# A change to a kernel

A Trainium2 kernel in raw Bass. Each change is traced through the code before it is run; then its result is given, and at the end why.

## The inputs

From the reference program:

~~~python
D_MODEL = 1024
BATCH = 1
SEQ = 256
DEPTH = 1
N_META = 16
EPS = 1e-6
MLA_HEADS = 8
Q_LORA = 384
KV_LORA = 256
QK_NOPE = 64
QK_ROPE = 32
V_DIM = 64
ROPE_BASE = 10000.0
Q_BLOCK = 128
LRU_WIDTH = D_MODEL
LRU_BLOCKS = 8
LRU_BW = LRU_WIDTH // LRU_BLOCKS
CONV_WIDTH = 4
LRU_C = 8.0
N_EXPERTS = 32
TOP_K = 4
D_FF = D_MODEL
SWIGLU_ALPHA = 1.702
SWIGLU_LIMIT = 7.0
EXPERT_BLOCK = 128
OFF_CQ = 0
OFF_CKV = OFF_CQ + Q_LORA
OFF_KR = OFF_CKV + KV_LORA
OFF_RX = OFF_KR + QK_ROPE
OFF_RG = OFF_RX + LRU_WIDTH
OFF_GATE = OFF_RG + LRU_WIDTH
D_IN = OFF_GATE + 2 * D_MODEL
kernel_name = 'hybrid_mla_rglru_moe_meta'
_drawn_inputs = setup_inputs
def setup_inputs(seed: int = 0) -> dict:
    key = jax.random.key(seed)
    ks = jax.random.split(key, 32)
    f32 = jnp.float32
    def nrm(k, shape, scale):
        return jax.random.normal(k, shape, f32) * scale
    def gain(k, shape):
        return 1.0 + 0.01 * jax.random.normal(k, shape, f32)
    L = DEPTH
    a0 = jax.random.uniform(ks[13], (L, LRU_WIDTH), f32, 0.9, 0.999)
    return {
        'x': nrm(ks[0], (BATCH, SEQ, D_MODEL), 1.0),
        'meta_tokens': nrm(ks[1], (N_META, D_MODEL), 1.0),
        'norm_mix_g': gain(ks[2], (L, D_MODEL)),
        'w_in': nrm(ks[3], (L, D_MODEL, D_IN), D_MODEL ** -0.5),
        'b_gate': nrm(ks[4], (L, 2 * D_MODEL), 0.02),
        'q_norm_g': gain(ks[5], (L, Q_LORA)),
        'w_uq': nrm(ks[6], (L, Q_LORA, MLA_HEADS * (QK_NOPE + QK_ROPE)), Q_LORA ** -0.5),
        'kv_norm_g': gain(ks[7], (L, KV_LORA)),
        'w_ukv': nrm(ks[8], (L, KV_LORA, MLA_HEADS * (QK_NOPE + V_DIM)), KV_LORA ** -0.5),
        'w_ao': nrm(ks[9], (L, MLA_HEADS * V_DIM, D_MODEL), (MLA_HEADS * V_DIM) ** -0.5),
        'conv_w': nrm(ks[10], (L, CONV_WIDTH, LRU_WIDTH), CONV_WIDTH ** -0.5),
        'conv_b': nrm(ks[11], (L, LRU_WIDTH), 0.02),
        'w_rg_a': nrm(ks[12], (L, LRU_BLOCKS, LRU_BW, LRU_BW), LRU_BW ** -0.5),
        'b_rg_a': nrm(ks[14], (L, LRU_WIDTH), 0.02),
        'w_rg_x': nrm(ks[15], (L, LRU_BLOCKS, LRU_BW, LRU_BW), LRU_BW ** -0.5),
        'b_rg_x': nrm(ks[16], (L, LRU_WIDTH), 0.02),
        'rg_lambda': jnp.log(a0) - jnp.log1p(-a0),
        'w_ro': nrm(ks[17], (L, LRU_WIDTH, D_MODEL), LRU_WIDTH ** -0.5),
        'w_out': nrm(ks[18], (L, D_MODEL, D_MODEL), D_MODEL ** -0.5),
        'norm_ffn_g': gain(ks[19], (L, D_MODEL)),
        'w_router': nrm(ks[20], (L, D_MODEL, N_EXPERTS), D_MODEL ** -0.5),
        'b_router': nrm(ks[21], (L, N_EXPERTS), 0.01),
        'w_up': nrm(ks[22], (L, N_EXPERTS, D_MODEL, 2 * D_FF), D_MODEL ** -0.5),
        'b_up': nrm(ks[23], (L, N_EXPERTS, 2 * D_FF), 0.02),
        'w_down': nrm(ks[24], (L, N_EXPERTS, D_FF, D_MODEL), D_FF ** -0.5),
        'b_down': nrm(ks[25], (L, N_EXPERTS, D_MODEL), 0.02),
        'norm_final_g': gain(ks[26], (D_MODEL,)),
    }
def setup_inputs(seed=0):
    import zlib
    import numpy as np
    out = dict(_drawn_inputs(seed))
    spreads = {}
    factors = {'b_gate': 3.245,
     'q_norm_g': 4.503,
     'kv_norm_g': 3.686,
     'b_rg_a': 33.802,
     'b_rg_x': 13.977,
     'b_up': 5.218,
     'b_down': 20.99,
     'norm_final_g': 176.431,
     'conv_b': 3.084,
     'norm_ffn_g': 3.097,
     'b_router': 4.33}
    for name, (base, spread) in spreads.items():
        noise = np.random.default_rng([zlib.crc32(name.encode()), seed]).standard_normal(out[name].shape)
        drawn = base * np.exp(spread * noise) if base else spread * noise
        out[name] = __import__('jax').numpy.asarray(drawn.astype(out[name].dtype))
    for name, factor in factors.items():
        out[name] = (out[name] * factor).astype(out[name].dtype)
    return out
~~~

## The kernel

This version passes the check below. Parts that the changes do not touch are left out, as marked.

~~~python
import math
from contextlib import ExitStack
import numpy as np
import concourse.bass as bass
from concourse import mybir
F32 = mybir.dt.float32
I32 = mybir.dt.int32
ALU = mybir.AluOpType
ACT = mybir.ActivationFunctionType
AX_X = mybir.AxisListType.X
P = 128
D = 1024
# ... lines 13 to 23 left out
E = 32
TOP_K = 4
# ... lines 26 to 33 left out
KT = D // P
QT = Q_LORA // P
KVT = KV_LORA // P
TT = SEQ // P
# ... lines 38 to 40 left out
KEYS_AT = (slice(0, KEYS0), slice(KEYS0, KEYS))
# ... lines 42 to 44 left out
SLOT = 2048
CAP = 64
BLOCKS = SEQ // CAP
UNROLL = 4
# ... lines 49 to 56 stand in the diff
            ("conv_b", 8), ("b_rg_a", 8), ("b_rg_x", 8), ("rg_lambda", 8), ("norm_ffn_g", 8)]
VEC_AT = {}
_n = 0
for _name, _rows in VEC_ROWS:
    VEC_AT[_name] = _n
    _n += _rows
NVEC = _n
CA = {}
_n = 0
for _name, _w in (("ones", 128), ("ident", 128), ("mask", 272), ("rot", 32), ("cos", T), ("sin", T), ("head", 2), ("fold", 32)):
# ... lines 67 to 72 stand in the diff
    CB[_name] = (_n, _n + _w)
    _n += _w
# ... lines 75 to 88 left out
    a[:, slice(*CA["fold"])] = np.tile(np.eye(ROPE, dtype=np.float32), (P // ROPE, 1))
# ... lines 90 to 121 left out
def pack_mixer(g):
    packed = np.zeros((M0, P, SLOT), np.float32)
    for n, (kind, a, w) in enumerate(LOADS):
# ... lines 125 to 141 left out
            else:
                flat = m[:, :, a:a + w]
# ... lines 144 to 157 stand in the diff
        SPARE = 32
        work = sb("work", [P, WORK])
        ps = ctx.enter_context(nc.psum_tensor("ps", [P, 8, 512], F32))
        at = [0]
        def view(n, start=None):
            a = at[0] if start is None else start
            if start is None:
                at[0] += n
            assert a + n <= WORK, (a, n)
            return work[:, a:a + n]
# ... lines 168 to 191 left out
        S = view(2 * 2 * KEYS, gel_at + KT * SEQ + 128).rearrange("p (k c t) -> p k c t", k=2, c=2)
# ... lines 193 to 206 left out
        spread = view(P, rg_at + KT * T + T)
# ... lines 208 to 222 stand in the diff
        xeT = view(KT * P, LATE + 4736).rearrange("p (k t) -> p k t", k=KT)
        bias = view(D, LATE + 4736)
        hT = view(KT * P, LATE + 4736).rearrange("p (k t) -> p k t", k=KT)
        actT2 = view(512, LATE + 4736).rearrange("p (j t) -> p j t", j=4)
# ... lines 227 to 233 stand in the diff
        lgs = view(TT * (TOP_K + E), LATE + 6272).rearrange("p (i e) -> p i e", i=TT)
        lg = lgs[:, :, TOP_K:]
# ... lines 236 to 242 stand in the diff
        w12_22 = view(SLOT, SPARE + UNIT + SLOT).rearrange("p (k n) -> p k n", k=4)
        w21_11 = view(SLOT, SPARE + 2 * UNIT).rearrange("p (k n) -> p k n", k=4)
# ... lines 245 to 262 left out
        def quad(j):
# ... lines 264 to 273 stand in the diff
        pick_e = ca[:, late_ca + 656:late_ca + 656 + NCOL]
        flag_i = sb("flag_i", [1, 1], I32)
# ... lines 276 to 280 left out
        RING = [ring_unit(j) for j in range(6)] + [spare_unit(0), spare_unit(1), ring_unit(6), ring_unit(7),
# ... lines 282 to 289 left out
        ident = ca[:, slice(*CA["ident"])]
        ones = ca[:, slice(*CA["ones"])]
# ... lines 292 to 297 left out
        def v(name, i):
            c = VEC_AT[name] + i
            return vec[:, c:c + 1]
# ... lines 301 to 322 left out
        rs2 = col(2)
# ... lines 324 to 326 left out
        cmax = col(2)
# ... lines 328 to 333 left out
        weights_used = sem("weights_used")
        const_in, vec_in_s, x_in_s = (
            sem(n) for n in ("const_in", "vec_in_s", "x_in_s"))
        xT_in_s = [sem(f"xT_in{c}") for c in range(4)]
        head_in = [sem(f"head_in{c}") for c in range(4)]
        moe_in, bdn_in, gfin_in = (
            sem(n) for n in ("moe_in", "bdn_in", "gfin_in"))
        dve_chain = sem("dve_chain")
        softplus_in, sp_exp, hc_ready, consts_set = (
# ... lines 343 to 350 stand in the diff
        lora_std, lora_ready, krot_done, qrot_done, rope_ready = (
            sem(n) for n in ("lora_std", "lora_ready", "krot_done", "qrot_done", "rope_ready"))
# ... lines 353 to 360 left out
        branch_done, branch_read, h_half, h_sumsq = (
            sem(n) for n in ("branch_done", "branch_read", "h_half", "h_sumsq"))
        wsum_ready, msum_ready, product_done = (
# ... lines 364 to 382 stand in the diff
            sem(n) for n in ("lin_ready", "act_ready", "actT_done", "actT_ready", "y_ready"))
        turn2_done, turn2_ready, y2_ready, last_scat = (
            sem(n) for n in ("turn2_done", "turn2_ready", "y2_ready", "last_scat"))
# ... lines 386 to 405 left out
        def _(spe):
# ... lines 407 to 410 left out
            for n, (kind, a, w) in enumerate(LOADS):
# ... lines 412 to 419 left out
                used = load_width(kind, w)
# ... lines 421 to 424 left out
            def fetch(n, c):
                r = UNITS_E * (n % 2) + c
                spe.dma_start(RING[r], w_exp[n, c // 2, :, UNIT * (c % 2):UNIT * (c % 2) + UNIT]).then_inc(unit_loaded[r], 16)
            def fetch_half(n, c, h):
                r = UNITS_E * (n % 2) + c
                a = UNIT * (c % 2) + SLOT * h
# ... lines 431 to 456 stand in the diff
                    else:
                        spe.wait_ge(weights_used, used + SPAN)
# ... lines 459 to 502 left out
        def _(pe):
# ... lines 504 to 795 left out
            def turn_h(i, c):
                pe.wait_ge(h_half, ((2, 1), (3, 4))[i][c])
                for k in range(4 * c, 4 * c + 4):
# ... lines 799 to 815 stand in the diff
            product(4, m11, w12_22).then_inc(product_done, 1)
            pe.wait_ge(recT_read, 2)
            product(5, m22, w21_11).then_inc(product_done, 1)
# ... lines 819 to 832 left out
            product(2, m21_22, w11, 2, 4).then_inc(weights_used, 1)
            pe.wait_ge(msum_ready, 5)
# ... lines 835 to 872 stand in the diff
                    ins = nc.tensor.transpose(ps[:, bank, P * i:P * i + P], gpick[:, i, :], ident)
                return ins
            def scatter(i, rows, turned):
                for c in range(2):
                    ins = nc.tensor.matmul(ps[:, 4 + 2 * i + c, :], turned[CAP * c:CAP * c + CAP, i, :],
# ... lines 878 to 892 stand in the diff
            def turn_act():
# ... lines 894 to 914 left out
            def alone(n):
                landings = 1 if n < 2 else 1 + min(n, 8) // 2 + (n >= E - 2)
                def unit_of(c):
# ... lines 918 to 923 stand in the diff
                def unit_of(c):
# ... lines 925 to 927 left out
            def even(n, unit_of):
                def at_start(k):
# ... lines 930 to 944 left out
            def odd(n, unit_of):
                def between(k):
# ... lines 947 to 962 left out
                pe.wait_ge(xeT_ready, n + 3)
# ... lines 964 to 993 stand in the diff
            up_bias(1)
# ... lines 995 to 1114 left out
        def _(act):
# ... lines 1116 to 1119 left out
            act.wait_ge(softplus_in, 1)
            nc.scalar.activation(sp[:, 0:8], sp[:, 0:8], ACT.Exp, scale=-1.0).then_inc(sp_exp, 1)
# ... lines 1122 to 1128 stand in the diff
            def read(job):
                n = JOB[job]
# ... lines 1131 to 1190 left out
            def attention_exp(s):
# ... lines 1192 to 1194 left out
                for b in range(TT):
                    for c in range(2):
                        j = 4 * (s % 2) + 2 * b + c
                        rows = S[:, s % 2, c, KEYS_AT[b]]
                        ins = nc.scalar.activation(rows, rows, ACT.Exp, bias=nmx[:, j:j + 1], accum_out=sm[:, j:j + 1])
                ins.then_inc(exp_done, 1)
            def moe_loads(job):
                kind, i = job
                if kind == "ga" and i < 4:
# ... lines 1204 to 1210 stand in the diff
                    act.dma_start(brt, b_router[0:1, :].broadcast_to([P, E])).then_inc(moe_in, 16)
                if job == ("ga", 6):
                    act.dma_start(upper, cb_in[:, slice(*CB["upper"])]).then_inc(moe_in, 16)
# ... lines 1214 to 1221 left out
            def decay(p):
# ... lines 1223 to 1225 left out
                for k in range(2):
                    i = 2 * p + k
                    nc.scalar.activation(av[:, k, :], tr[:, k, :], ACT.Exp, bias=hc[:, i:i + 1], scale=hc[:, i:i + 1])
                    nc.scalar.activation(th[:, k, :], tr[:, k, :], ACT.Tanh, bias=nhc[:, i:i + 1],
                                         scale=nhc[:, i:i + 1])
# ... lines 1231 to 1254 left out
            for j in range(4):
# ... lines 1256 to 1290 stand in the diff
                for h in range(2):
# ... lines 1292 to 1308 stand in the diff
                act.wait_ge(glu_ready, n + 1)
                nc.scalar.activation(sg, hg, ACT.Sigmoid, scale=ALPHA).then_inc(sig_done, 1)
# ... lines 1311 to 1315 left out
            def odd(n):
                act.wait_ge(gpickT_done, n + 1)
                read_route(gpickT, 2).then_inc(gpickT_ready, 1)
                act.wait_ge(glu_ready, n + 1)
# ... lines 1320 to 1326 stand in the diff
            even(0)
            act.wait_ge(glu_ready, 2)
            nc.scalar.activation(sg, hg, ACT.Sigmoid, scale=ALPHA).then_inc(sig_done, 1)
            act.wait_ge(gpickT_done, 2)
            read_route(gpickT, 2).then_inc(gpickT_ready, 1)
# ... lines 1332 to 1338 stand in the diff
                for u in range(0, UNROLL, 2):
# ... lines 1340 to 1356 left out
            with act.If(over > 0):
                with act.Fori(0, BLOCKS - 1) as j:
                    with act.Fori(0, E) as e:
# ... lines 1360 to 1367 stand in the diff
                        act.wait_ge(glu_ready, n + 1)
                        nc.scalar.activation(sg, hg, ACT.Sigmoid, scale=ALPHA).then_inc(sig_done, 1)
# ... lines 1370 to 1390 left out
        def _(dve):
            chain = [0]
            def link(ins):
                chain[0] += 1
                ins.then_inc(dve_chain, 1)
                dve.wait_ge(dve_chain, chain[0])
# ... lines 1397 to 1413 left out
            V.tensor_scalar(hbg, vec[:, VEC_AT["b_gate"]:VEC_AT["b_gate"] + 16], 0.5, None, ALU.mult)
# ... lines 1415 to 1679 left out
            for i in range(KT):
# ... lines 1681 to 1687 stand in the diff
            rec_sums()
            dve.wait_ge(recT_read, 2)
# ... lines 1690 to 1694 left out
            dve.wait_ge(recT_read, 4)
# ... lines 1696 to 1704 stand in the diff
                                          ALU.is_equal, ALU.mult)
# ... lines 1706 to 1709 left out
            def logits(i):
# ... lines 1711 to 1737 stand in the diff
            add_half(0, 1, 4, 0.5)
            link(add_half(1, 1, 4, 0.5))
            dve.wait_ge(product_done, 2)
            add_half(0, 0, 5, 0.5)
            link(add_half(1, 0, 5, 0.5))
            dve.wait_ge(product_done, 3)
            add_half(0, 0, 6, 0.5)
            link(add_half(1, 1, 6, 0.5))
# ... lines 1746 to 1752 stand in the diff
            V.tensor_scalar(ss2[:, 0:1], ss2[:, 0:1], 1.0 / D, EPS, ALU.mult, ALU.add).then_inc(h_var, 1)
            dve.wait_ge(h_std, 1)
            link(V.reciprocal(rs2[:, 0:1], rs2[:, 0:1]))
# ... lines 1756 to 1784 stand in the diff
                ins = V.scalar_tensor_tensor(out=posm[:, :, E * j:E * j + w], in0=rank[:, :, 0:w], scalar=1.0,
# ... lines 1786 to 1794 left out
                    ins = V.tensor_scalar(gate[:, i, E * j:E * j + w], lg[:, i, 0:w], esum[:, i:i + 1], None, ALU.mult)
# ... lines 1796 to 1805 stand in the diff
                dve.wait_ge(weights_used, used)
                V.tensor_scalar(hg, ps[:, 0, :], LIMIT, None, ALU.min).then_inc(glu_ready, 1)
                V.tensor_scalar(hl, ps[:, 1, :], LIMIT, -LIMIT, ALU.min, ALU.max).then_inc(hidden_read, 1)
                dve.wait_ge(hidden_read, n + 1)
                V.scalar_tensor_tensor(out=hl, in0=hl, scalar=1.0, in1=hg, op0=ALU.add, op1=ALU.mult)\
                 .then_inc(lin_ready, 1)
                dve.wait_ge(lin_ready, n + 1)
                dve.wait_ge(sig_done, n + 1)
                V.tensor_tensor(hl, hl, sg, ALU.mult).then_inc(act_ready, 1)
# ... lines 1815 to 1869 left out
            V.reciprocal(rsf[:, 1:2], rsf[:, 1:2]).then_inc(f_rs, 1)
            dve.wait_ge(f_rs, 2)
# ... lines 1872 to 1878 stand in the diff
    arrays = {k: np.ascontiguousarray(np.asarray(a)) for k, a in inputs.items()}
    arrays["vec"] = np.ascontiguousarray(np.concatenate([arrays[name].reshape(rows, P) for name, rows in VEC_ROWS], axis=0).T)
# ... lines 1881 to 1886 stand in the diff
    units = np.concatenate([up.reshape(E, KT // SPAN, P, SPAN * SLOT), down.reshape(E, 4 // SPAN, P, SPAN * SLOT)],
# ... lines 1888 to 1900 left out
~~~

## The check

Each version is built for the chip and then run in the instruction-level simulator with its race detector on. The run must end, and the outputs must be finite and agree with the reference within bounds. A version can fail by a data race, a semaphore race, a deadlock, NaN or inf, wrong values, a read of memory that it has not written, or a refusal by the build. The simulator fills memory that was never written with NaN and refuses most reads of bytes that still belong to an earlier tile.

## Change 1, to the kernel above

~~~diff
--- before.py
+++ after.py
@@ -49,8 +49,8 @@
 PAIRED = (E - 12) // UNROLL
 PER_EXPERT = 12
 SPAN = 2
-HALVED = (0, 1, 2, 3, 4, 5, 10, 11)
-SECOND_HALVED = (7, 8, 9, 10, 11)
+HALVED = (0, 1, 2, 4, 5, 10, 11)
+SECOND_HALVED = (6, 7, 8, 9, 10, 11)
 UNITS_E = PER_EXPERT // SPAN
 NCOL = E * BLOCKS + UNROLL
 VEC_ROWS = [("norm_mix_g", 8), ("q_norm_g", 3), ("kv_norm_g", 2), ("b_gate", 16), ("conv_w", 32),
@@ -67,6 +67,7 @@
     CA[_name] = (_n, _n + _w)
     _n += _w
 NCA = _n
+LATE_CA = CA["mask"][0] + 656 + NCOL
 CB = {}
 _n = 0
 for _name, _w in (("upper", 128), ("slot_id", 128), ("pick", NCOL), ("block_base", NCOL)):
@@ -144,14 +145,14 @@
         packed[n, :, :load_width(kind, w)] = flat.reshape(P, -1)
     return packed
 def layer(nc, x_in, xT_in, vec_in, ca_in, cb_in, w_mix, b_gate,
-          norm_ffn_g, w_router, b_router, w_exp, b_up, b_down, norm_final_g, out):
+          w_router, b_router, w_exp, b_up, b_down, norm_final_g, out):
     with ExitStack() as ctx:
         def sb(name, shape, dt=F32):
             return ctx.enter_context(nc.sbuf_tensor(name, shape, dt))
         def sem(name):
             return ctx.enter_context(nc.semaphore(name))
         ring = sb("ring", [P, SLOTS, SLOT])
-        ca = sb("ca", [P, NCA])
+        ca = sb("ca", [P, LATE_CA + 144])
         vec = sb("vec", [P, NVEC])
         small = sb("small", [P, 160])
         WORK = 22944
@@ -208,15 +209,15 @@
         mT = view(KT * SEQ, rg_at).rearrange("p (k t) -> p k t", k=KT)
         UNIT = SPAN * SLOT
         LATE = SPARE + 4 * UNIT
-        xn2 = view(TT * D, LATE).rearrange("p (i d) -> p i d", i=TT)
-        sqx = xn2
-        gfin = xn2[:, 0, :]
+        sqx = view(TT * D, LATE).rearrange("p (i d) -> p i d", i=TT)
         X = view(TT * D, LATE + 2048).rearrange("p (i d) -> p i d", i=TT)
-        hg = view(512, LATE + 2048)
-        hl = view(512, LATE + 2560)
-        sg = view(512, LATE + 3072)
-        actT = view(512, LATE + 3584).rearrange("p (j t) -> p j t", j=4)
-        y = view(512, LATE + 3584)
+        gfin = X[:, 0, :]
+        seventh = view(SLOT, LATE)
+        hg = view(512, LATE)
+        hl = view(512, LATE + 512)
+        sg = view(512, LATE + 1024)
+        actT = view(512, LATE + 1536).rearrange("p (j t) -> p j t", j=4)
+        y = view(512, LATE + 1536)
         bup = view(512, LATE + 4096)
         sel = view(2 * CAP, LATE + 4608).rearrange("p (b t) -> p b t", b=2)
         selm = view(TT * E, LATE + 4608 + CAP).rearrange("p (i e) -> p i e", i=TT)
@@ -227,7 +228,7 @@
         gpickT = view(TT * P, LATE + 5760).rearrange("p (i t) -> p i t", i=TT)
         wr = view(KT * E, LATE + 5760).rearrange("p (k e) -> p k e", k=KT)
         rank = view(TT * E, LATE + 5760).rearrange("p (i e) -> p i e", i=TT)
-        pick = view(TT * P, LATE + 6016).rearrange("p (i u t) -> p i u t", i=TT, u=2)
+        pick = [view(P, LATE + 6016 + P * (1 - i)).rearrange("p (u t) -> p u t", u=2) for i in range(TT)]
         upper = view(P, LATE + 6016)
         logT = view(P, LATE + 6144)
         gpick = view(TT * P, LATE + 6272).rearrange("p (i t) -> p i t", i=TT)
@@ -236,7 +237,6 @@
         brt = view(E, LATE + 6344)
         block_base = view(NCOL, LATE + 6376)
         assert LATE + 6528 <= WORK
-        counts = view(E, 0)
         def weight_block(kind, a):
             return ring[:, LOAD_AT[(kind, a)] % SLOTS, :].rearrange("p (k n) -> p k n", k=4)
         w22, w21, w11, w12 = (weight_block("out", n) for n in range(4))
@@ -264,10 +264,12 @@
             i, c = QUADS[j]
             return gtok[:, i, 512 * c:512 * c + 512]
         y2 = hg
-        gpickT2 = view(TT * P, LATE + 3072).rearrange("p (i t) -> p i t", i=TT)
-        gffn = view(D, SPARE + 2 * UNIT)
-        topless = view(TT * (TOP_K + E), SPARE + 2 * UNIT + D).rearrange("p (i e) -> p i e", i=TT)
+        gpickT2 = view(TT * P, LATE + 1024).rearrange("p (i t) -> p i t", i=TT)
+        hT2 = view(KT * P, LATE).rearrange("p (k t) -> p k t", k=KT)
+        BDN = ((0, ca[:, LATE_CA:LATE_CA + 144]), (144, vec[:, 0:80]), (224, view(32, 0)))
+        g8 = vec[:, VEC_AT["norm_ffn_g"]:VEC_AT["norm_ffn_g"] + KT].rearrange("p (k a) -> p k a", a=1)
         late_ca = CA["mask"][0]
+        topless = ca[:, late_ca:late_ca + TT * (TOP_K + E)].rearrange("p (i e) -> p i e", i=TT)
         posm = ca[:, late_ca:late_ca + TT * NCOL].rearrange("p (i n) -> p i n", i=TT)
         gate = ca[:, late_ca + 264:late_ca + 264 + TT * NCOL].rearrange("p (i n) -> p i n", i=TT)
         slot_id = ca[:, late_ca + 528:late_ca + 656]
@@ -343,8 +345,8 @@
             sem(n) for n in ("softplus_in", "sp_exp", "hc_ready", "consts_set"))
         xsq_act, xsum_done, xstd_done, xn_ready = (
             sem(n) for n in ("xsq_act", "xsum_done", "xstd_done", "xn_ready"))
-        rstd_ready, rstd_done, sel0_ready, logits_read, xw_ready = (
-            sem(n) for n in ("rstd_ready", "rstd_done", "sel0_ready", "logits_read", "xw_ready"))
+        rstd_ready, rstd_done, logits_read, xw_ready = (
+            sem(n) for n in ("rstd_ready", "rstd_done", "logits_read", "xw_ready"))
         xs_read = sem("xs_read")
         proj_done, proj_read, lora_sq, lora_sum, lora_var = (
             sem(n) for n in ("proj_done", "proj_read", "lora_sq", "lora_sum", "lora_var"))
@@ -364,19 +366,21 @@
             sem(n) for n in ("wsum_ready", "msum_ready", "product_done"))
         asum_ready, token_done, token_read, gate_summed, gate_tanh = (
             sem(n) for n in ("asum_ready", "token_done", "token_read", "gate_summed", "gate_tanh"))
-        rec_ready, recT_done, recT_read, bias_in, gffn_in = (
-            sem(n) for n in ("rec_ready", "recT_done", "recT_read", "bias_in", "gffn_in"))
+        rec_ready, recT_done, recT_read = (
+            sem(n) for n in ("rec_ready", "recT_done", "recT_read"))
+        seventh_in, ahead_in = (sem(n) for n in ("seventh_in", "ahead_in"))
         wsum4_ready, osum_ready = (sem(n) for n in ("wsum4_ready", "osum_ready"))
-        h_var, h_std, xn2_ready = (
-            sem(n) for n in ("h_var", "h_std", "xn2_ready"))
+        gather_head, xeT_head = (sem(n) for n in ("gather_head", "xeT_head"))
+        h_var, h_std = (
+            sem(n) for n in ("h_var", "h_std"))
         wr_ready, hT_done, hT_ready, hT_ready2, logits_done = (
             sem(n) for n in ("wr_ready", "hT_done", "hT_ready", "hT_ready2", "logits_done"))
         mask_ready, gexp_done, pos_done, logT_done, logT_ready, gate_ready = (
             sem(n) for n in ("mask_ready", "gexp_done", "pos_done", "logT_done", "logT_ready", "gate_ready"))
         gateT_done, flag_ready, pick_ready, route_ready = (
             sem(n) for n in ("gateT_done", "flag_ready", "pick_ready", "route_ready"))
-        gather_done, xeT_ready, seeded, counts_read = (
-            sem(n) for n in ("gather_done", "xeT_ready", "seeded", "counts_read"))
+        gather_done, xeT_ready, counts_read = (
+            sem(n) for n in ("gather_done", "xeT_ready", "counts_read"))
         gpickT_done, gpickT_ready, hidden_read, glu_ready, sig_done = (
             sem(n) for n in ("gpickT_done", "gpickT_ready", "hidden_read", "glu_ready", "sig_done"))
         lin_ready, act_ready, actT_done, actT_ready, y_ready = (
@@ -431,26 +435,38 @@
                 spe.dma_start(RING[r][:, SLOT * h:SLOT * h + SLOT], w_exp[n, c // 2, :, a:a + SLOT]).then_inc(unit_loaded[r], 16)
             for c in range(6):
                 spe.wait_ge(weights_used, M0 - SLOTS + SPAN * (c + 1))
-                fetch(0, c)
+                if c == 3:
+                    fetch_half(0, 3, 0)
+                    spe.dma_start(RING[3][:, SLOT:2 * SLOT], w_exp[2, 1, :, UNIT + SLOT:UNIT + 2 * SLOT]).then_inc(ahead_in, 16)
+                else:
+                    fetch(0, c)
+                if c == 2:
+                    fetch_half(1, 0, 0)
             fetch_half(1, 5, 1)
             spe.wait_ge(recT_done, 4)
-            fetch(1, 0)
+            fetch_half(1, 0, 1)
             fetch_half(1, 1, 0)
             spe.wait_ge(product_done, 1)
             fetch_half(1, 1, 1)
+            spe.wait_ge(product_done, 2)
+            fetch_half(1, 4, 0)
             spe.wait_ge(product_done, 3)
             fetch_half(1, 5, 0)
             for h in range(4):
                 spe.wait_ge(weights_used, M0 - 4 + h + 1)
                 fetch_half(1, 2 + h // SPAN, h % SPAN)
             fetch_half(1, 4, 1)
-            spe.wait_ge(xn2_ready, TT + 1)
-            fetch_half(1, 4, 0)
+            spe.wait_ge(h_sumsq, TT + 1)
+            spe.wait_ge(logT_done, TT)
+            spe.dma_start(seventh, w_exp[0, 1, :, UNIT + SLOT:UNIT + 2 * SLOT]).then_inc(seventh_in, 16)
             for n in range(2, 8):
                 for c in range(UNITS_E):
                     r = UNITS_E * (n % 2) + c
                     used = M0 + PER_EXPERT * (n - 2) + SPAN * c
-                    if n < 4 and r in HALVED:
+                    if n == 2 and c == 3:
+                        spe.wait_ge(weights_used, used + 1)
+                        fetch_half(n, c, 0)
+                    elif n < 4 and r in HALVED:
                         for h in range(SPAN):
                             spe.wait_ge(weights_used, used + h + 1)
                             fetch_half(n, c, h)
@@ -799,17 +815,25 @@
                     ins = nc.tensor.transpose(ps[:, 4 + 2 * i + c, P * (k % 4):P * (k % 4) + P],
                                               X[:, i, P * k:P * k + P], ident)
                 ins.then_inc(hT_done, 1)
-            def router(i):
+            def router(i, turned):
                 pe.wait_ge(hT_ready, i + 1)
                 for k in range(KT):
                     if k == 4:
                         pe.wait_ge(hT_ready2, i + 1)
+                    if i == 1 and k == 6:
+                        pe.wait_ge(hT_ready, 3)
                     q = E * (k % 4)
-                    ins = nc.tensor.matmul(ps[q:q + E, 0, 0:P], wr[:, k, :], hT[:, k, :], start=(k < 4), stop=(k >= 4))
+                    ins = nc.tensor.matmul(ps[q:q + E, 0, 0:P], wr[:, k, :], turned[:, k, :], start=(k < 4), stop=(k >= 4))
                 ins.then_inc(logT_done, 1)
             def fold(i):
                 pe.wait_ge(logT_ready, i + 1)
                 nc.tensor.matmul(ps[:, (1, 3)[i], 0:E], logT, pick_e[:, 0:E], start=True, stop=True).then_inc(logits_done, 1)
+            def turn_last():
+                pe.wait_ge(hT_ready, 2)
+                pe.wait_ge(h_half, 4)
+                for k in range(4, KT):
+                    ins = nc.tensor.transpose(ps[:, (7, 6)[k // 6], P * (k % 2):P * (k % 2) + P], X[:, 1, P * k:P * k + P], ident)
+                ins.then_inc(hT_done, 1)
             pe.wait_ge(token_read, 12)
             pe.wait_ge(osum_ready, 5)
             pe.wait_ge(recT_read, 1)
@@ -835,38 +859,37 @@
             product(3, m21, w12, 0, 2)
             turn_h(1, 0)
             product(3, m21, w12, 2, 4).then_inc(weights_used, 1)
-            pe.wait_ge(wr_ready, 1)
-            router(0)
-            turn_h(1, 1)
+            pe.wait_ge(wr_ready, 2)
+            router(0, hT)
+            turn_last()
             fold(0)
-            def up_bias(par):
-                for q in range(4):
+            router(1, hT2)
+            nc.tensor.matmul(ps[:, 5, 0:192], ident, X[:, 0, 0:192], start=True, stop=True)
+            fold(1)
+            def up_bias(par, lo=0, hi=4):
+                for q in range(lo, hi):
                     c, b = q % 2, q // 2
                     nc.tensor.matmul(ps[CAP * c:CAP * c + CAP, b, :], sel[E * q:E * q + E, par, :],
                                      bup[E * q:E * q + E, :], start=True, stop=False)
             def seed(i, c):
                 return nc.tensor.matmul(ps[:, 4 + 2 * i + c, :], ident, X[:, i, 512 * c:512 * c + 512], start=True, stop=True)
             seed(0, 0)
-            router(1)
+            pe.wait_ge(mask_ready, 1)
+            nc.tensor.matmul(ps[:, 7, 0:E], upper, selm[:, 0, :], start=True, stop=True).then_inc(pos_done, 1)
+            nc.tensor.matmul(ps[:, 2, 0:E], ones, selm[:, 0, :], start=True, stop=False)
+            pe.wait_ge(mask_ready, 2)
+            nc.tensor.matmul(ps[:, 2, 0:E], upper, selm[:, 1, :], start=False, stop=True).then_inc(pos_done, 1)
             seed(0, 1)
-            fold(1)
-            seed(1, 0)
-            pe.wait_ge(mask_ready, 1)
-            nc.tensor.matmul(ps[:, 2, 0:E], upper, selm[:, 0, :], start=True, stop=True)
-            nc.tensor.matmul(ps[:, 2, E:2 * E], ones, selm[:, 0, :], start=True, stop=False, skip_group_check=True)
-            pe.wait_ge(mask_ready, 2)
-            nc.tensor.matmul(ps[:, 2, E:2 * E], upper, selm[:, 1, :], start=False, stop=True, skip_group_check=True)\
-              .then_inc(pos_done, 1)
-            nc.tensor.matmul(ps[:, 3, 0:E], ones, selm[:, 0, :], start=True, stop=False)
-            nc.tensor.matmul(ps[:, 3, 0:E], ones, selm[:, 1, :], start=False, stop=True).then_inc(pos_done, 1)
-            pe.wait_ge(sel0_ready, 1)
-            pe.wait_ge(logits_read, 1)
-            up_bias(0)
-            def gather(h, bank):
-                for j in range(4):
+            def gather(h, bank, lo=0):
+                for j in range(lo, 4):
                     for i in range(TT):
-                        ins = nc.tensor.matmul(ps[:, bank, P * j:P * j + P], xn2[:, i, P * (4 * h + j):P * (4 * h + j) + P],
-                                               pick[:, i, :, :], start=(i == 0), stop=(i == TT - 1))
+                        ins = nc.tensor.matmul(ps[:, bank, P * j:P * j + P], X[:, i, P * (4 * h + j):P * (4 * h + j) + P],
+                                               pick[i], start=(i == 0), stop=(i == TT - 1))
+                return ins
+            def gather_first(i):
+                for j in range(2):
+                    ins = nc.tensor.matmul(ps[:, 6 + j, 0:P], X[:, i, P * j:P * j + P], pick[i],
+                                           start=(i == 0), stop=(i == TT - 1))
                 return ins
             def turn_route(bank):
                 for i in range(TT):
@@ -878,15 +901,19 @@
                                            rows[CAP * c:CAP * c + CAP, :], start=False, stop=True,
                                            skip_group_check=True)
                 return ins
-            def up(u, unit_of, at_start, between):
+            def up(u, unit_of, at_start, between, own_last=False):
                 for k in range(KT):
                     at_start(k)
                     if k % SPAN == 0:
                         wu = unit_of(k // SPAN).rearrange("p (s n) -> p s n", s=SPAN)
+                    wk = wu[:, k % SPAN, :]
+                    if own_last and k == KT - 1:
+                        pe.wait_ge(seventh_in, 16)
+                        wk = seventh
                     for q in range(4):
                         c, b = q % 2, q // 2
                         ins = nc.tensor.matmul(ps[CAP * c:CAP * c + CAP, b, :], xeT[:, k, CAP * (u % 2):CAP * (u % 2) + CAP],
-                                               wu[:, k % SPAN, 512 * q:512 * q + 512], start=False, stop=(k == KT - 1))
+                                               wk[:, 512 * q:512 * q + 512], start=False, stop=(k == KT - 1))
                     ins.then_inc(weights_used, 1)
                     between(k)
                 return ins
@@ -918,6 +945,8 @@
                     r = UNITS_E * (n % 2) + c
                     halves = (n >= 1 and r in SECOND_HALVED) + (n >= 2 and r in HALVED)
                     pe.wait_ge(unit_loaded[r], 16 * (landings + halves))
+                    if n == 2 and c == 3:
+                        pe.wait_ge(ahead_in, 16)
                     return RING[r]
                 return unit_of
             def paired(it, u):
@@ -964,30 +993,46 @@
                 pe.wait_ge(act_ready, n + 1)
                 turn_act()
                 down(n, unit_of)
-            pe.wait_ge(xn2_ready, TT)
+            pe.wait_ge(pick_ready, 1)
+            gather_first(0)
             pe.wait_ge(pick_ready, 2)
-            pe.wait_ge(counts_read, 1)
-            gather(0, 3).then_inc(gather_done, 1)
-            seed(1, 1).then_inc(seeded, 1)
+            gather_first(1).then_inc(gather_head, 1)
+            pe.wait_ge(logits_read, 1)
+            up_bias(0)
             def first_start(k):
-                if k % 4 == 0:
-                    pe.wait_ge(xeT_ready, k // 4 + 1)
+                if k == 0:
+                    pe.wait_ge(xeT_head, 1)
+                if k == 2:
+                    pe.wait_ge(xeT_ready, 1)
+                if k == 4:
+                    pe.wait_ge(xeT_ready, 2)
             def first_between(k):
+                if k == 0:
+                    gather(0, 3, 2).then_inc(gather_done, 1)
+                    nc.tensor.matmul(ps[:, 7, 0:E], ones, selm[:, 0, :], start=True, stop=False)
+                    nc.tensor.matmul(ps[:, 7, 0:E], ones, selm[:, 1, :], start=False, stop=True).then_inc(pos_done, 1)
                 if k == 1:
-                    pe.wait_ge(xn2_ready, TT + 1)
                     gather(1, 2).then_inc(gather_done, 1)
+                if k == 2:
+                    seed(1, 0)
+                if k == 6:
+                    pe.wait_ge(counts_read, 1)
+                    seed(1, 1)
                 if k == 4:
                     pe.wait_ge(gate_ready, 1)
                     for i in range(TT):
                         ins = nc.tensor.transpose(ps[:, 2, P * i:P * i + P], gate[:, i, 0:P], ident)
                     ins.then_inc(gateT_done, 1)
-            up(0, alone(0), first_start, first_between)
+            up(0, alone(0), first_start, first_between, own_last=True)
             pe.wait_ge(y_ready, 1)
-            pe.wait_ge(bdn_in, 32)
+            pe.wait_ge(bdn_in, 16 * len(BDN))
             for i in range(TT):
-                for c in range(2):
-                    nc.tensor.matmul(ps[:, 4 + 2 * i + c, :], gpickT[CAP * c:CAP * c + E, i, :], y[CAP * c:CAP * c + E, :],
-                                     start=False, stop=True, skip_group_check=True)
+                for q in range(4):
+                    for o, rows in BDN:
+                        a = 256 * (q % 2) + o
+                        w = rows.shape[1]
+                        nc.tensor.matmul(ps[:, 4 + 2 * i + q // 2, a:a + w], gpickT[E * q:E * q + E, i, :],
+                                         rows[E * q:E * q + E, :], start=False, stop=True, skip_group_check=True)
             pe.wait_ge(route_ready, 1)
             turn_route(2).then_inc(gpickT_done, 1)
             pe.wait_ge(hidden_read, 1)
@@ -1122,7 +1167,7 @@
             for c in range(4):
                 act.wait_ge(xT_in_s[c], 16)
                 nc.scalar.activation(xsq[:, 2 * c:2 * c + 2, :], xT[:, 2 * c:2 * c + 2, :], ACT.Square).then_inc(xsq_act, 1)
-            act.dma_start(ca[:, P:], ca_in[:, P:]).then_inc(const_in, 16)
+            act.dma_start(ca[:, P:NCA], ca_in[:, P:]).then_inc(const_in, 16)
             nc.scalar.activation(dummy[:, 1:2], dummy[:, 1:2], ACT.Sqrt)
             act.wait_ge(xsum_done, 1)
             nc.scalar.activation(rx_std, ps[:, 7, 0:T // 4], ACT.Sqrt, bias=epsc, scale=1.0 / D).then_inc(xstd_done, 1)
@@ -1204,7 +1249,7 @@
                     c, b = i % 2, i // 2
                     act.dma_start(bup[E * i:E * i + E, :], b_up[0, :, F * b + 512 * c:F * b + 512 * c + 512]).then_inc(moe_in, 16)
                 if job == ("ga", 3):
-                    act.dma_start(bias, b_gate[0:1, D:2 * D].broadcast_to([P, D])).then_inc(bias_in, 16)
+                    act.dma_start(bias, b_gate[0:1, D:2 * D].broadcast_to([P, D])).then_inc(moe_in, 16)
                 if job == ("ga", 4):
                     act.dma_start(wr, w_router[0].rearrange("(k p) e -> p k e", p=P)).then_inc(moe_in, 16)
                 if job == ("ga", 5):
@@ -1256,35 +1301,41 @@
                 act.wait_ge(gate_summed, j + 1)
                 nc.scalar.activation(quad(j), quad(j), ACT.Tanh, scale=0.5).then_inc(gate_tanh, 1)
             act.wait_ge(product_done, 2)
-            act.dma_start(gffn, norm_ffn_g[0:1, :].broadcast_to([P, D])).then_inc(gffn_in, 16)
-            def read_hT(i):
+            for o, rows in BDN:
+                act.dma_start(rows, b_down[:, o:o + rows.shape[1]]).then_inc(bdn_in, 16)
+            def read_hT(i, turned):
                 act.wait_ge(hT_done, 2 + i)
-                nc.scalar.activation(hT[:, 0:4, :], ps[:, 4 + 2 * i, :].rearrange("p (k t) -> p k t", k=4),
+                nc.scalar.activation(turned[:, 0:4, :], ps[:, 4 + 2 * i, :].rearrange("p (k t) -> p k t", k=4),
                                      ACT.Copy).then_inc(hT_ready, 1)
-            def read_logT(i):
-                act.wait_ge(logT_done, i + 1)
-                nc.scalar.activation(logT, ps[:, 0, 0:P], ACT.Copy).then_inc(logT_ready, 1)
             act.wait_ge(h_half, 2)
             nc.scalar.activation(sqx[:, 0, :], X[:, 0, :], ACT.Square, accum_out=ss2[:, 0:1]).then_inc(h_sumsq, 1)
-            read_hT(0)
+            read_hT(0, hT)
             act.wait_ge(h_var, 1)
             nc.scalar.activation(rs2[:, 0:1], ss2[:, 0:1], ACT.Sqrt).then_inc(h_std, 1)
             act.wait_ge(h_half, 3)
             nc.scalar.activation(sqx[:, 1, 0:512], X[:, 1, 0:512], ACT.Square, accum_out=ss2[:, 1:2]).then_inc(h_sumsq, 1)
-            read_logT(0)
-            read_hT(1)
+            read_hT(1, hT2)
+            act.wait_ge(logT_done, 1)
+            nc.scalar.activation(logT, ps[:, 0, 0:P], ACT.Copy).then_inc(logT_ready, 1)
             act.wait_ge(h_half, 4)
             nc.scalar.activation(sqx[:, 1, 512:1024], X[:, 1, 512:1024], ACT.Square, accum_out=ss2h).then_inc(h_sumsq, 1)
+            act.wait_ge(hT_done, 4)
+            nc.scalar.activation(hT2[:, 6:8, :], ps[:, 6, 0:2 * P].rearrange("p (k t) -> p k t", k=2), ACT.Copy)\
+              .then_inc(hT_ready, 1)
             act.wait_ge(h_sumsq, 3)
             act.wait_ge(h_var, 2)
             nc.scalar.activation(rs2[:, 1:2], ss2h, ACT.Sqrt, bias=ssb, scale=1.0 / D).then_inc(h_std, 1)
-            read_logT(1)
+            act.wait_ge(logT_done, 2)
+            nc.scalar.activation(logT, ps[:, 0, 0:P], ACT.Copy).then_inc(logT_ready, 1)
             act.wait_ge(mask_ready, TT)
+            act.wait_ge(xeT_head, 1)
             for i in range(TT):
                 nc.scalar.activation(lg[:, i, :], lg[:, i, :], ACT.Exp, bias=nm1[:, i:i + 1]).then_inc(gexp_done, 1)
-            def read_gather(h, bank):
-                nc.scalar.activation(xeT[:, 4 * h:4 * h + 4, :], ps[:, bank, :].rearrange("p (j t) -> p j t", j=4),
-                                     ACT.Copy).then_inc(xeT_ready, 1)
+            def read_gather(h, bank, lo=0):
+                for j in range(lo, 4):
+                    ins = nc.scalar.activation(xeT[:, 4 * h + j, :], ps[:, bank, P * j:P * j + P], ACT.Copy,
+                                               scale=v("norm_ffn_g", 4 * h + j))
+                return ins
             def read_route(turned, bank):
                 return nc.scalar.activation(turned, ps[:, bank, 0:SEQ].rearrange("p (i t) -> p i t", i=TT), ACT.Copy)
             def read_act(n, turned, banks, o):
@@ -1292,17 +1343,10 @@
                     act.wait_ge(actT_done, n * 2 + (h + 1))
                     nc.scalar.activation(turned[:, 2 * h:2 * h + 2, :],
                                          ps[:, banks[h], o[h]:o[h] + 256].rearrange("p (j t) -> p j t", j=2), ACT.Copy)                      .then_inc(actT_ready, 1)
-            act.wait_ge(pos_done, 2)
-            nc.scalar.activation(counts, ps[:, 3, 0:E], ACT.Copy).then_inc(counts_read, 1)
             act.wait_ge(gather_done, 1)
-            read_gather(0, 3)
-            act.wait_ge(seeded, 1)
-            act.wait_ge(xn2_ready, TT + 1)
-            act.wait_ge(hT_done, 2 * TT)
-            for c in range(2):
-                act.dma_start(y[CAP * c:CAP * c + E, :], b_down[0, :, 512 * c:512 * c + 512]).then_inc(bdn_in, 16)
+            read_gather(0, 3, 2).then_inc(xeT_ready, 1)
             act.wait_ge(gather_done, 2)
-            read_gather(1, 2)
+            read_gather(1, 2).then_inc(xeT_ready, 1)
             act.wait_ge(gateT_done, 1)
             read_route(gpickT, 2).then_inc(y_ready, 1)
             def even(n):
@@ -1320,7 +1364,7 @@
                 nc.scalar.activation(sg, hg, ACT.Sigmoid, scale=ALPHA).then_inc(sig_done, 1)
                 for h in range(2):
                     act.wait_ge(gather_done, n + (h + 2))
-                    read_gather(h, 3 - h)
+                    read_gather(h, 3 - h).then_inc(xeT_ready, 1)
                 read_act(n, actT, (3, 2), (0, 0))
                 act.wait_ge(weights_used, n * PER_EXPERT + (M0 + PER_EXPERT))
                 nc.scalar.activation(y, ps[:, 3, :], ACT.Copy).then_inc(y_ready, 1)
@@ -1332,7 +1376,7 @@
             read_act(1, actT, (3, 2), (0, 0))
             for h in range(2):
                 act.wait_ge(gather_done, 3 + h)
-                read_gather(h, 2)
+                read_gather(h, 2).then_inc(xeT_ready, 1)
             act.wait_ge(weights_used, M0 + 2 * PER_EXPERT)
             nc.scalar.activation(y, ps[:, 3, :], ACT.Copy).then_inc(y_ready, 1)
             with act.Fori(0, (E - 4) // UNROLL) as it:
@@ -1360,8 +1404,7 @@
                         n = j * E + e + E
                         act.wait_ge(gather_done, n + 1)
                         for h in range(2):
-                            ins = nc.scalar.activation(xeT[:, 4 * h:4 * h + 4, :],
-                                                       ps[:, 3 - h, :].rearrange("p (j t) -> p j t", j=4), ACT.Copy)
+                            ins = read_gather(h, 3 - h)
                         ins.then_inc(xeT_ready, 1)
                         act.wait_ge(gpickT_done, n)
                         read_route(gpickT, 2).then_inc(gpickT_ready, 1)
@@ -1681,7 +1724,7 @@
                 merge_attn(i)
             dve.wait_ge(attn_ready, NU)
             row_sums(x11, x12, x21, x22)
-            dve.wait_ge(bias_in, 16)
+            dve.wait_ge(moe_in, 16 * 11)
             link(V.tensor_tensor(b_step, b_step, b_lo, ALU.subtract))
             gate_sums()
             row_sums(g11, g12, g21, g22)
@@ -1696,9 +1739,11 @@
             V.tensor_tensor(m21_22, m21, m22, ALU.add).then_inc(msum_ready, 1)
             V.tensor_tensor(m21, m21, m11, ALU.subtract).then_inc(msum_ready, 1)
             def pick_tokens(n):
-                at_slot = slot_id.rearrange("p (i u t) -> p i u t", i=1, u=2).broadcast_to([P, TT, 2, CAP])
-                wanted = posm[:, :, bass.ds(n, 2)].rearrange("p i (u t) -> p i u t", t=1).broadcast_to([P, TT, 2, CAP])
-                return V.tensor_tensor(pick, at_slot, wanted, ALU.is_equal)
+                for i in range(TT):
+                    for u in range(2):
+                        ins = V.tensor_scalar(pick[i][:, u, :], slot_id[:, 0:CAP], posm[:, i, bass.ds(n + u, 1)], rs2[:, i:i + 1],
+                                              ALU.is_equal, ALU.mult)
+                return ins
             def route(n):
                 for i in range(TT):
                     ins = V.tensor_scalar(gpick[:, i, :], slot_id, posm[:, i, bass.ds(n, 1)], gate[:, i, bass.ds(n, 1)],
@@ -1711,27 +1756,26 @@
                 dve.wait_ge(logits_done, i + 1)
                 link(V.scalar_tensor_tensor(out=lg[:, i, :], in0=ps[:, (1, 3)[i], 0:E], scalar=rs2[:, i:i + 1], in1=brt,
                                             op0=ALU.mult, op1=ALU.add))
-                if i == 1:
+                if i == 0:
                     dve.sem_inc(logits_read, 1)
                 link(V.max(t8[:, i, :], lgs[:, i, :]))
             def choose(i):
                 link(V.match_replace(topless[:, i, :], t8[:, i, :], lgs[:, i, :], MASKED))
                 V.tensor_tensor(selm[:, i, :], topless[:, i, TOP_K:], lg[:, i, :], ALU.not_equal).then_inc(mask_ready, 1)
-            def normed(i, lo, hi):
-                V.scalar_tensor_tensor(out=xn2[:, i, lo:hi], in0=X[:, i, lo:hi], scalar=rs2[:, i:i + 1], in1=gffn[:, lo:hi],
-                                       op0=ALU.mult, op1=ALU.mult).then_inc(xn2_ready, 1)
+            def rank_pick(i, bank):
+                dve.wait_ge(pos_done, i + 1)
+                link(V.scalar_tensor_tensor(out=rank[:, i, :], in0=ps[:, bank, 0:E], scalar=1.0, in1=selm[:, i, :],
+                                            op0=ALU.add, op1=ALU.mult))
+                for u in range(2):
+                    ins = V.tensor_scalar(pick[i][:, u, :], slot_id[:, 0:CAP], rank[:, i, u:u + 1], rs2[:, i:i + 1],
+                                          ALU.is_equal, ALU.mult)
+                ins.then_inc(pick_ready, 1)
             def add_half(i, c, bank, scale):
                 xi = X[:, i, 512 * c:512 * c + 512]
                 return V.scalar_tensor_tensor(out=xi, in0=ps[:, bank, :], scalar=scale, in1=xi, op0=ALU.mult, op1=ALU.add)
-            def copy_hT(i, done):
-                dve.wait_ge(hT_done, done)
-                V.tensor_copy(hT[:, 4:8, :], ps[:, 5 + 2 * i, :].rearrange("p (k t) -> p k t", k=4))\
-                 .then_inc(hT_ready2, 1)
-            dve.wait_ge(moe_in, 16 * 10)
-            g8 = vec[:, VEC_AT["norm_ffn_g"]:VEC_AT["norm_ffn_g"] + KT].rearrange("p (k a) -> p k a", a=1)
             V.tensor_tensor(wr, wr, g8.broadcast_to([P, KT, E]), ALU.mult).then_inc(wr_ready, 1)
             V.tensor_scalar(sel[:, 0, :], ones[:, 0:CAP], pick_e[:, 0:1], None, ALU.mult)\
-             .then_inc(sel0_ready, 1)
+             .then_inc(wr_ready, 1)
             V.memset(lgs[:, :, 0:TOP_K], -MASKED)
             dve.wait_ge(x_in_s, 16 * TT)
             dve.wait_ge(product_done, 1)
@@ -1746,7 +1790,8 @@
             dve.wait_ge(weights_used, M0 - 3)
             add_half(0, 1, 0, 0.5).then_inc(h_half, 1)
             link(add_half(0, 0, 0, -0.5))
-            copy_hT(0, 1)
+            dve.wait_ge(hT_done, 1)
+            V.tensor_copy(hT[:, 4:8, :], ps[:, 5, :].rearrange("p (k t) -> p k t", k=4)).then_inc(hT_ready2, 1)
             dve.wait_ge(weights_used, M0 - 2)
             add_half(0, 0, 1, 0.5).then_inc(h_half, 1)
             dve.wait_ge(h_sumsq, 1)
@@ -1756,29 +1801,25 @@
             dve.wait_ge(weights_used, M0 - 1)
             add_half(1, 0, 2, 0.5).then_inc(h_half, 1)
             link(add_half(1, 1, 2, -0.5))
-            dve.wait_ge(gffn_in, 16)
-            normed(0, 0, D)
             dve.wait_ge(h_sumsq, 2)
             V.tensor_scalar(ssb, ss2[:, 1:2], 1.0 / D, EPS, ALU.mult, ALU.add).then_inc(h_var, 1)
             dve.wait_ge(weights_used, M0)
             add_half(1, 1, 3, 0.5).then_inc(h_half, 1)
-            copy_hT(1, 4)
+            dve.wait_ge(hT_done, 4)
+            V.tensor_copy(hT2[:, 4:6, :], ps[:, 7, 0:2 * P].rearrange("p (k t) -> p k t", k=2)).then_inc(hT_ready2, 1)
             logits(0)
             choose(0)
             dve.wait_ge(h_std, 2)
             link(V.reciprocal(rs2[:, 1:2], rs2[:, 1:2]))
-            normed(1, 0, 512)
             logits(1)
+            choose(1)
+            rank_pick(0, 7)
+            dve.wait_ge(mask_ready, TT)
+            rank_pick(1, 2)
             V.tensor_scalar(nm1.rearrange("p (i k) -> p i k", k=1), t8[:, :, TOP_K:TOP_K + 1], -1.0, None, ALU.mult)
-            choose(1)
-            normed(1, 512, D)
-            dve.wait_ge(mask_ready, TT)
-            dve.wait_ge(pos_done, 1)
-            link(V.scalar_tensor_tensor(out=rank, in0=ps[:, 2, 0:TT * E].rearrange("p (i e) -> p i e", i=TT), scalar=1.0,
-                                        in1=selm, op0=ALU.add, op1=ALU.mult))
-            V.tensor_tensor(pick, slot_id.rearrange("p (i u t) -> p i u t", i=1, u=2).broadcast_to([P, TT, 2, CAP]),
-                            rank[:, :, 0:2].rearrange("p i (u t) -> p i u t", t=1).broadcast_to([P, TT, 2, CAP]),
-                            ALU.is_equal).then_inc(pick_ready, 2)
+            dve.wait_ge(gather_head, 1)
+            V.tensor_tensor(xeT[:, 0:2, :], ps[:, 6:8, 0:P], g8[:, 0:2, :].broadcast_to([P, 2, P]), ALU.mult)\
+             .then_inc(xeT_head, 1)
             for j in range(BLOCKS + 1):
                 w = min(E, NCOL - E * j)
                 bb = block_base[:, E * j:E * j + w].rearrange("p (a n) -> p a n", a=1).broadcast_to([P, TT, w])
@@ -1796,10 +1837,11 @@
             ins.then_inc(gate_ready, 1)
             dve.wait_ge(gate_ready, 1)
             route(0)
-            dve.wait_ge(pos_done, 2)
+            dve.wait_ge(pos_done, 3)
             select(1, 1).then_inc(route_ready, 1)
+            dve.wait_ge(pos_done, 3)
+            V.tensor_reduce(cmax[:, 0:1], ps[:, 7, 0:E], AX_X, ALU.max).then_inc(counts_read, 1)
             dve.wait_ge(counts_read, 1)
-            link(V.tensor_reduce(cmax[:, 0:1], counts, AX_X, ALU.max))
             link(V.tensor_scalar(cmax[:, 1:2], cmax[:, 0:1], CAP + 0.5, None, ALU.is_gt))
             V.tensor_copy(flag_i[0:1, 0:1], cmax[0:1, 1:2]).then_inc(flag_ready, 1)
             def activation(n, used):
@@ -1872,7 +1914,7 @@
             V.scalar_tensor_tensor(out=fin[:, 1, 0:512], in0=ps[:, 6, :], scalar=rsf[:, 1:2],
                                    in1=gfin[:, 0:512], op0=ALU.mult, op1=ALU.mult).then_inc(fin_dve, 1)
 _INS = ["x", "xT", "vec", "ca", "cb", "w_mix", "b_gate",
-        "norm_ffn_g", "w_router", "b_router", "w_exp", "b_up", "b_down", "norm_final_g"]
+        "w_router", "b_router", "w_exp", "b_up", "b_down", "norm_final_g"]
 def kernel(**inputs):
     import concourse.bacc as _bacc
     from concourse.bass_utils import run_bass_kernel_spmd as _run
@@ -1881,6 +1923,7 @@
     h0 = np.concatenate([arrays["meta_tokens"], arrays["x"][0]], axis=0)
     arrays["xT"] = np.ascontiguousarray(h0.T.reshape(KT, P, T).transpose(1, 0, 2))
     arrays["w_mix"] = pack_mixer(arrays)
+    arrays["b_down"] = np.ascontiguousarray(arrays["b_down"][0].reshape(E, 4, D // 4).transpose(1, 0, 2).reshape(4 * E, D // 4))
     arrays["ca"], arrays["cb"] = constants()
     up = arrays.pop("w_up")[0].reshape(E, KT // SPAN, SPAN, P, 2 * F).transpose(0, 1, 3, 2, 4)
     down = arrays.pop("w_down")[0].reshape(E, 4 // SPAN, 2 * SPAN, P, D).transpose(0, 1, 3, 2, 4)
~~~

### Trace

1. Hunks in order.
- HALVED loses 3; SECOND_HALVED gains 6. LATE_CA is new and `ca` grows.
- The `norm_ffn_g` input, xn2 and gffn go.
- hg, hl, sg, actT and y move to LATE; `seventh` and hT2 share it. gfin moves to X.
- pick becomes two tiles, topless moves into ca, and `counts` goes.
- BDN stores b_down in ca, vec and work[0:32].
- Semaphores: seventh_in, ahead_in, gather_head and xeT_head are new; sel0_ready, xn2_ready, seeded, bias_in and gffn_in go.
- SP fetches change; PE gets turn_last, split router order, gather_first and new banks.
- ACT scales gathered tokens; DVE gets rank_pick. The host reshapes b_down.

2. Space. CA offsets: ones 0, ident 128, mask 256, rot 528, cos 560, sin 832, head 1104, fold 1106, NCA 1138. NCOL = 132, so LATE_CA = 256+656+132 = 1044 and ca is 1188 wide. The 50 extra columns are 200 bytes. The full total cannot be formed because SLOTS is left out.

3. BDN. The widths are 144+80+32 = 256. ca[1044:1188] starts where pick_e ends and covers old sin, head and fold. vec rows sum to norm_ffn_g at 93..100, so vec[0:80] spares g8. The DMAs wait for `product_done, 2`, after the mixer's biases and rope tables have served. The owner of work[0:32] is partly in left-out lines. PE waits for bdn_in 48, three DMAs of 16.

4. Does b_down land correctly? Host row 32q+e, column o holds b_down[e, 256q+o]. PE writes bank 4+2i+q//2 at 256*(q%2)+o, which matches. Its left operand is gpickT[32q:32q+32], the transposed gate columns of block q. The gate loop writes the same `lg` product for every block, so all four row groups hold the gate.

5. Those matmuls use row tiles 0 and 32 into one bank, at different columns of the same partitions. The Trainium skill's PSUM page warns that different row tiles may collide in one bank and quadrant. Is that certain here? Its tensor-engine page says MATMULs start and finish in program order, yet tiles overlap. So on silicon this is a real hazard. Nothing printed shows whether the check models it, so it remains a risk.

6. Expert loads. r=3: half 0 of expert 0 gives 16, and the second half of expert 2 goes early under ahead_in. Expert 2 waits for 16*2 plus ahead_in 16; `fetch_half(2,3,0)` waits for M0+7, after k=6. Expert 4 needs 48, from three landings. r=6 at expert 1 needs 32: two halves. r=10 at expert 3 needs 64: four halves. Counts close.

7. Data of `seventh`: w_exp[0,1, UNIT+SLOT:] is c=3, half 1, hence k=7. The DMA waits for `h_sumsq` 3 (all squares into sqx) and `logT_done` 2 (router(1) has read hT2). hg is first written after the weights_used value of the end of up(0), so k=7 has read it. X starts at LATE+2048, clear of it.

8. Ring early fetches. (1,4,0) covers w21_11 at SPARE+2*UNIT; product(5) reads that and makes product_done 2. (1,0,0), presumably work[32:2080], now needs only the weights_used wait instead of recT_done 4. The tensors there are left out, so it cannot be settled.

9. Transposes. turn_last puts k=4,5 in bank 7 and k=6,7 in bank 6. Bank 6 was read by read_hT(1); `hT_ready, 2` closes that. DVE copies 4:6 (hT_ready2 = 2) and ACT copies 6:8 (hT_ready = 3). Router(1) waits for 2, then hT_ready2 2 at k=4, then 3 at k=6. hT2 overwrites sqx[:,0,:]: ACT passed h_var 1, which follows h_sumsq 1, and DVE also waited for h_sumsq 1.

10. Could this circle wait? PE router(0) needs wr_ready 2, two early DVE increments. ACT then reads bank 6, then logT 1, then waits for h_half 4. DVE reaches h_half 4 after h_sumsq 2, already given by ACT at h_half 3. fold(0) needs logT_ready 1. Router(1) rewrites bank 0 only after it. No cycle.

11. Fold and pos. fold(0) uses bank 1 and fold(1) bank 3, after h_half 4. Filler uses bank 5 after hT_ready2 1. Pos 0 uses bank 7, after hT_ready2 2; pos 1 uses bank 2. rank_pick(0) reads selm[0] with no own mask wait, but pos_done 1 follows PE's mask_ready 1. pick[0] covers logT, read by fold(1) before logits(1); pick[1] covers `upper`, last read before pos_done 2.

12. First gather. Banks 6 and 7: rank_pick(0) has read 7 (pick_ready 1), hT_ready 3 frees 6. DVE writes xeT[0:2] from both banks, one PSUM input. PE's k=0 waits for xeT_head before bank 7 takes counts. gather(0,3,2) uses bank 3, read by logits(1) before mask_ready 2. gather(1,2) uses bank 2, read before pick_ready 2. Gate transposes reuse bank 2 after xeT_ready 2. seed(1,1) waits for counts_read.

13. counts_read at k=6: DVE needs gexp, ACT's exp needs xeT_head and mask_ready 2, and pos_done 3 comes at k=0. gate_ready at k=4 depends only on these. nm1 is written before the xeT_head instruction on the FIFO DVE queue, so the exp bias is ready. sel[:,1] covers selm, and its write waits for pos_done 3. No hang.

14. Scaling. pick now holds rs2 at selected slots, X stays unscaled, and evacuation multiplies by norm_ffn_g per partition with columns 4h+j. The product equals old xn2 times pick. Both halves of slot_id must repeat; route already compares 128 columns to one expert for both halves, consistent with that. Overflow calls read_gather too, and X is no longer covered by hg.

15. `moe_in` is now 11 DMAs: four bup, wr, brt, upper, bias and three unprinted that make up the old 10. DVE waits before gate_sums; ACT's visible ga jobs precede its gate_summed waits. The remaining issue points are left out.

16. The printed lines close. The riskiest new access is `seventh` over sqx and hT2, closed by `spe.wait_ge(logT_done, TT)` with `h_sumsq, TT + 1`. The doubts are the earlier (1,0,0) fetch and the row tiles of step 5. A pass is forecast; a data race would be the likeliest failure.

Verdict before the run: it passes the check (chance of passing: 75 in 100).

### Result

The version failed with a data race.

~~~text
PsumBankConflict: PSUM bank conflict (core 0): PE WRITE(ps) and the earlier PE WRITE(ps) both use PSUM bank 4, partitions 0-31, and nothing orders them: the earlier instruction is PE instruction #665 and engine PE is only synchronized with PE instructions through #649. PSUM collision: two Tensor Engine matmuls from different row tiles (stationary operands at SBUF partitions 0 and 32, tiling mode 32x128) write the same PSUM bank quadrant (partitions 0-127 and 0-127) without ordering. The PE array runs different row tiles of one tiling mode concurrently; on trn2 this is NRT error 1004 (PSUM_COLLISION) at 4 or more fp32 columns per matmul and silently wrong sums at 1-2 columns.
Prior Instruction I-1392 :  PE Matmult out=[dt.float32@ps_set+2272:[[4096, 128], [1, 32]]] in=[dt.float32@work_set:[[22944, 32], [1, 32]], dt.float32@work_set+22176:[[22944, 32], [1, 128]]] start_tensor_calc=False stop_tensor_calc=True tile_size=(32, 128) tile_position=(0, 0) 
Current Instruction I-1393 :  PE Matmult out=[dt.float32@ps_set+2304:[[4096, 128], [1, 144]]] in=[dt.float32@ca_set+39060:[[1188, 32], [1, 144]], dt.float32@work_set+756384:[[22944, 32], [1, 128]]] start_tensor_calc=False stop_tensor_calc=True tile_size=(32, 128) tile_position=(32, 0) 
~~~

## Trying a fix

Step 5 found this. I-1392 is `q` 0, `o` 224 (2048 + 224 = 2272); I-1393 is `q` 1, `o` 0 (2304), both in bank 4, from row tiles 0 and 32. Tiles 64 and 96 share bank 5 likewise; `i` 1 repeats both.

~~~diff
--- before.py
+++ after.py
@@ -369,5 +369,5 @@
         rec_ready, recT_done, recT_read = (
             sem(n) for n in ("rec_ready", "recT_done", "recT_read"))
-        seventh_in, ahead_in = (sem(n) for n in ("seventh_in", "ahead_in"))
+        seventh_in, ahead_in, bdn_even = (sem(n) for n in ("seventh_in", "ahead_in", "bdn_even"))
         wsum4_ready, osum_ready = (sem(n) for n in ("wsum4_ready", "osum_ready"))
         gather_head, xeT_head = (sem(n) for n in ("gather_head", "xeT_head"))
@@ -1027,11 +1027,16 @@
             pe.wait_ge(y_ready, 1)
             pe.wait_ge(bdn_in, 16 * len(BDN))
-            for i in range(TT):
-                for q in range(4):
-                    for o, rows in BDN:
-                        a = 256 * (q % 2) + o
-                        w = rows.shape[1]
-                        nc.tensor.matmul(ps[:, 4 + 2 * i + q // 2, a:a + w], gpickT[E * q:E * q + E, i, :],
-                                         rows[E * q:E * q + E, :], start=False, stop=True, skip_group_check=True)
+            for odd_q in range(2):
+                for i in range(TT):
+                    for q in (odd_q, odd_q + 2):
+                        for o, rows in BDN:
+                            a = 256 * odd_q + o
+                            w = rows.shape[1]
+                            ins = nc.tensor.matmul(ps[:, 4 + 2 * i + q // 2, a:a + w], gpickT[E * q:E * q + E, i, :],
+                                                   rows[E * q:E * q + E, :], start=False, stop=True,
+                                                   skip_group_check=True)
+                if odd_q == 0:
+                    ins.then_inc(bdn_even, 1)
+                    pe.wait_ge(bdn_even, 1)
             pe.wait_ge(route_ready, 1)
             turn_route(2).then_inc(gpickT_done, 1)
~~~

Each pass now puts one row tile into each of banks 4 to 7. The odd tiles start after the last even matmul has completed, and the earlier ones complete before it. Columns and sums stay the same. One semaphore is added where the change had removed five and added four. The wait needs only an earlier PE instruction, so it cannot deadlock. Faults behind this one, in later experts, remain the main risk. Chance of passing: 77 in 100.

The patched version passed the check.

The run confirms that the wait on `bdn_even` between the even and the odd tiles removes the reported conflict, and that nothing behind it fails this check; the patched version was not run on a chip. The patch cures the fault. It gives up any overlap between the even and the odd row tiles, those of different banks included, and keeps the rest of the change.

## Why change 1 failed

The deciding rule is in the Trainium skill's PSUM page: different row tiles of one tiling mode must not write one bank and quadrant unordered, and disjoint columns do not help. Before the change, `gpickT[CAP * c:CAP * c + E, i, :]` went to bank `4 + 2 * i + c`, so each bank got a single row tile. A chip would be harmed: the page measured the error at 4 or more columns, and every width in `BDN` is larger.

The trace in hindsight. Step 5 found the fault and called it a real hazard, then discounted it: "Nothing printed shows whether the check models it, so it remains a risk." The check was stated to run a race detector, and the result counts a PSUM bank conflict as a data race. Comparing with the removed loop would have shown that the protection was lost.

Step 16's "The printed lines close" is false, since the printed `BDN` loop leaves the row tiles unordered; the same step repeats the doubt about them and still ranked `seventh` as the riskiest new access. The early fetch doubted in step 8 is unchanged in the patched version, which passed, so it was not a fault in this check.

To carry over. When a change spreads matmuls over more row tiles, tabulate row tile against PSUM bank and quadrant for all matmuls that no wait on completion separates. Writes from two row tiles of one tiling mode into one bank and quadrant must be ordered by completion, here with a semaphore wait, even at disjoint columns on the same engine.
